# A change to a kernel

A Trainium2 kernel in raw Bass. Each change is traced through the code before it is run; then its result is given, and at the end why.

## The inputs

From the reference program:

~~~python
D_MODEL = 1024
BATCH = 1
SEQ = 128
DEPTH = 1
DEC_BATCH = 1
DEC_SEQ = 512
PAST_LEN = 128
GRID_W = 64
D_CONV = D_MODEL // 2
CONV_GROUPS = 8
CONV_WIDTH = 3
GLA_HEADS = 4
GLA_DV = (D_MODEL - D_CONV) // GLA_HEADS
GLA_DK = GLA_DV // 2
GLA_DK_TOT = GLA_HEADS * GLA_DK
GLA_DV_TOT = GLA_HEADS * GLA_DV
GLA_LOW_RANK = 16
GLA_TAU = 16.0
GLA_CHUNK = 64
N_EXPERTS = 16
EC_CAPACITY_FACTOR = 2
D_EXPERT = 1024
N_MOD = 6
EPS = 1e-6
SPLIT_SIZES = (D_CONV, D_CONV, D_CONV, GLA_DK_TOT, GLA_DK_TOT, GLA_DV_TOT, GLA_DV_TOT, 2 * GLA_LOW_RANK)
P_TOT = 3 * D_CONV + 2 * GLA_DK_TOT + 2 * GLA_DV_TOT + 2 * GLA_LOW_RANK
kernel_name = "hybrid_conv_gla_ec_moe_diffusion_step"
_drawn_inputs = setup_inputs
def setup_inputs(seed: int = 0) -> dict:
    key = jax.random.key(seed)
    ks = jax.random.split(key, 24)
    nrm = lambda k, shape, s: jax.random.normal(k, shape, jnp.float32) * s
    D = D_MODEL
    return {
        "x_prompt": nrm(ks[0], (BATCH, SEQ, D), 1.0),
        "x_sample": nrm(ks[1], (DEC_BATCH, DEC_SEQ, D), 1.0),
        "state_gla_fwd": nrm(ks[2], (DEC_BATCH, DEPTH, GLA_HEADS, GLA_DK, GLA_DV), 0.5),
        "state_gla_bwd": nrm(ks[3], (DEC_BATCH, DEPTH, GLA_HEADS, GLA_DK, GLA_DV), 0.5),
        "c": nrm(ks[4], (DEC_BATCH, D), 1.0),
        "c_ctx": nrm(ks[5], (D,), 1.0),
        "w_mod": nrm(ks[6], (DEPTH, D, N_MOD * D), 0.5 * D ** -0.5),
        "b_mod": nrm(ks[7], (DEPTH, N_MOD * D), 0.02),
        "g_norm1": 1.0 + nrm(ks[8], (DEPTH, D), 0.02),
        "g_norm2": 1.0 + nrm(ks[9], (DEPTH, D), 0.02),
        "w_in": nrm(ks[10], (DEPTH, D, P_TOT), D ** -0.5),
        "w_conv": nrm(ks[11], (DEPTH, CONV_WIDTH, D_CONV), CONV_WIDTH ** -0.5),
        "b_conv": nrm(ks[12], (DEPTH, D_CONV), 0.02),
        "w_a_up_f": nrm(ks[13], (DEPTH, GLA_LOW_RANK, GLA_DK_TOT), GLA_LOW_RANK ** -0.5),
        "b_a_f": 1.0 + nrm(ks[14], (DEPTH, GLA_DK_TOT), 0.5),
        "w_a_up_b": nrm(ks[15], (DEPTH, GLA_LOW_RANK, GLA_DK_TOT), GLA_LOW_RANK ** -0.5),
        "b_a_b": 1.0 + nrm(ks[16], (DEPTH, GLA_DK_TOT), 0.5),
        "g_gla_norm": 1.0 + nrm(ks[17], (DEPTH, GLA_HEADS, GLA_DV), 0.02),
        "w_out": nrm(ks[18], (DEPTH, D, D), D ** -0.5),
        "w_router": nrm(ks[19], (DEPTH, D, N_EXPERTS), D ** -0.5),
        "w_gate": nrm(ks[20], (DEPTH, N_EXPERTS, D, D_EXPERT), D ** -0.5),
        "w_up": nrm(ks[21], (DEPTH, N_EXPERTS, D, D_EXPERT), D ** -0.5),
        "w_down": nrm(ks[22], (DEPTH, N_EXPERTS, D_EXPERT, D), D_EXPERT ** -0.5),
        "g_final": 1.0 + nrm(ks[23], (D,), 0.02),
    }
def setup_inputs(seed=0):
    import zlib
    import numpy as np
    out = dict(_drawn_inputs(seed))
    spreads = {}
    factors = {'state_gla_fwd': 8.0,
     'state_gla_bwd': 8.0,
     'g_norm2': 7.779,
     'b_conv': 8.0,
     'g_gla_norm': 8.0,
     'g_final': 2.898}
    for name, (base, spread) in spreads.items():
        noise = np.random.default_rng([zlib.crc32(name.encode()), seed]).standard_normal(out[name].shape)
        drawn = base * np.exp(spread * noise) if base else spread * noise
        out[name] = __import__('jax').numpy.asarray(drawn.astype(out[name].dtype))
    for name, factor in factors.items():
        out[name] = (out[name] * factor).astype(out[name].dtype)
    return out
~~~

## The kernel

This version passes the check below. Parts that the changes do not touch are left out, as marked.

~~~python
from contextlib import ExitStack
import concourse.bass as bass
from concourse import mybir
F32 = mybir.dt.float32
F32R = mybir.dt.float32r
U32 = mybir.dt.uint32
I32 = mybir.dt.int32
ALU = mybir.AluOpType
ACT = mybir.ActivationFunctionType
AX = mybir.AxisListType
P = 128
D = 1024
KC = D // P
T_LAT, T_CTX = 512, 128
T = T_LAT + T_CTX
NT = T // P
# ... lines 17 to 19 left out
H, DK, DV = 4, 64, 128
C = 64
NCH, NCH_LAT = T // C, T_LAT // C
LR = 16
TAU = 16.0
E = 16
CAP_L, CAP_C = 2 * T_LAT // E, 2 * T_CTX // E
SLOTS = CAP_L + CAP_C
NMOD = 6
EPS = 1e-6
# ... lines 30 to 33 left out
RING_SLOTS = 8
SLOT = 4 * D * 4
RING = 229368 // 32 * 32 - RING_SLOTS * SLOT
A_X = WORK
A_CONST = A_X + 20480
A_G2B = A_CONST + 3680
A_GFIN = A_G2B + 8192
# ... lines 41 to 53 left out
W_HI = W_YT + 20480
W_XR = W_HI + 16384
B_XS = A_P2
B_XT = B_XS + 8192
B_G = B_XT + 6144
# ... lines 59 to 69 stand in the diff
    jobs += ["q0", "q1", "alow", "k0", "k1", "la0", "la1"]
    jobs += ["v0", "v1", "v2", "mod4", "v3", "v4", "ks0", "ks1", "modT4", "la2"]
# ... lines 72 to 85 left out
PLACES = [0, 1, 0, 1, 0, 1, 0, 0, 1, 1, 0, 0, 1, 1, 0, 0, 1, 1, 2, 3]
IN_COLS = {"xb": 0, "xc": 512, "xv": 1024, "qk": 1536, "v": 2048, "og": 2560}
# ... lines 88 to 96 left out
def job(name):
    return JOBS.index(name)
def build(nc, x_prompt, x_sample, s_fwd, s_bwd, c, c_ctx, w_mod, b_mod, g_norm1, g_norm2, w_in, w_conv, b_conv,
# ... lines 100 to 102 left out
    with ctx:
        def at(name, offset, shape, dt=F32):
            return nc.alloc_sbuf_tensor_at(name, shape, dt, offset=offset)
        def sem(name):
            return ctx.enter_context(nc.semaphore(name))
        const_next = [A_CONST]
        def small(name, shape, dt=F32):
            n = 4
            for s in shape[1:]:
                n *= s
            t = at(name, const_next[0], shape, dt)
            const_next[0] += (n + 31) // 32 * 32
            assert const_next[0] <= A_G2B
            return t
        x_sb = at("x_sb", A_X, [P, NT, D])
        ident = small("ident", [P, P])
# ... lines 119 to 121 left out
        scale2 = small("scale2", [P, KC, 2])
        eps_col = small("eps_col", [P, 1])
        one_col = small("one_col", [P, 1])
        rms = small("rms", [P, 6, NT])
        hrms = small("hrms", [P, 6, H])
# ... lines 127 to 133 stand in the diff
        gfin = at("gfin", A_GFIN, [P, D])
        hT = at("hT", R_HLO, [P, KC, T])
# ... lines 136 to 171 left out
        h2T = [at("h2T_0", A_GFIN, [P, KC, P]), at("h2T_1", RING + 4 * SLOT, [P, KC, P])]
        ring = [at(f"ring{i}", RING + i * SLOT, [P, 4, D]) for i in range(RING_SLOTS)]
        xs = at("xs", B_XS, [SLOTS, 2, D])
        xT = at("xT", B_XT, [P, 2, KC, 96])
        act_l = at("act_l", B_G, [P, 512])
# ... lines 177 to 188 stand in the diff
        topv_l = at("topv_l", RTK + 3072, [E, P])
        topv_c = at("topv_c", RTK + 3584, [E, P])
# ... lines 191 to 198 stand in the diff
            xr_ready hT_low hT_high raw_even raw_odd hT_hi_ready hT_ready whi_ready wlo_ready yThi_ready yTlo_ready alow_ready qk_first qk_second abs_ready min_ready softplus_ready cum_ready
            exp_b_ready exp_mb_ready dec_ready diff_ready exp_d_ready ks_ready ksT_ready v_sb_ready xc_ready
            u_ready conv_mid conv_ready ya_ready og_act og_ready kv_ready state_step att_ready o_sq o_norm
# ... lines 202 to 209 stand in the diff
         exp_b_ready, exp_mb_ready, dec_ready, diff_ready, exp_d_ready, ks_ready, ksT_ready, v_sb_ready, xc_ready,
         u_ready, conv_mid, conv_ready, ya_ready, og_act, og_ready, kv_ready, state_step, att_ready, o_sq,
# ... lines 212 to 221 stand in the diff
        hn_out = [sem(f"hn_out{i}") for i in range(2)]
        read_by = {"prm": [(param_ready, 1)], "alow": [(alow_ready, 1)], "pT": [(probsT_ready, 1)]}
# ... lines 224 to 250 left out
        def vec(t):
            return 0 if t < NT - 1 else 1
        def rounded(unit):
            return wo_hi[int(unit[2])] if unit[:2] == "wo" else w_hi
        def tile(t):
            return slice(t * P, (t + 1) * P)
# ... lines 257 to 262 left out
        def result(eng, name):
            eng.wait_ge(job_done, job(name) + 1)
            return pairs[job(name) % 4]
        def halves(ap):
# ... lines 267 to 285 stand in the diff
            def load_unit(n):
                name = UNITS[n]
                place, turns = unit_place(name)
                if turns:
                    last = max(i for i in range(n) if PLACES[i] == place)
                    sp.wait_ge(job_done, job(last_job(UNITS[last])) + 1)
                if name.startswith("mod"):
                    src = w_mod[0, :, 512 * int(name[3:]):512 * (int(name[3:]) + 1)]
                elif name.startswith("wo"):
                    src = w_out[0, :, 512 * int(name[2:]):512 * (int(name[2:]) + 1)]
                else:
                    src = w_in[0, :, IN_COLS[name]:IN_COLS[name] + 512]
                sp.dma_start(p1w[place][:, :, :], src.rearrange("(k p) n -> p k n", p=P)).then_inc(p1_full[place], 16)
            sp.dma_start(param_rows[R_C:R_C + KC, :], c[0].rearrange("(r p) -> r p", p=P)).then_inc(prm_in, 16)
            sp.dma_start(param_rows[R_C + KC:R_C + 2 * KC, :], c_ctx.rearrange("(r p) -> r p", p=P)).then_inc(prm_in, 16)
            sp.dma_start(param_rows[R_GLA:R_GLA + H, :], g_gla_norm[0]).then_inc(prm_in, 16)
            sp.dma_start(param_rows[R_BA:R_BA + H, 0:DK], b_a_f[0].rearrange("(h d) -> h d", d=DK)).then_inc(prm_in, 16)
            sp.dma_start(param_rows[R_BA:R_BA + H, DK:P], b_a_b[0].rearrange("(h d) -> h d", d=DK)).then_inc(prm_in, 16)
            load_unit(0)
            for t in range(NT):
                src = x_sample[0, tile(t), :] if t < NT - 1 else x_prompt[0]
                sp.dma_start(x_sb[:, t, :], src).then_inc(x_in[t], 16)
# ... lines 308 to 312 left out
            sp.wait_ge(decay_zero, 1)
# ... lines 314 to 318 left out
            sp.dma_start(w_router_sb[:, :, :], w_router[0].rearrange("(k p) n -> p k n", p=P)).then_inc(tail_in, 16)
# ... lines 320 to 322 left out
            sp.dma_start(states[0:DK, 0, :, :], s_fwd[0, 0].rearrange("h d v -> d h v")).then_inc(st_in, 16)
            sp.dma_start(states[DK:P, NCH_LAT - 1, :, :], s_bwd[0, 0].rearrange("h d v -> d h v")).then_inc(st_in, 16)
            for n in range(UNITS.index("wo0"), len(UNITS) - 2):
                load_unit(n)
            sp.wait_ge(fin_state, 1)
            sp.dma_start(new_f[0, 0].rearrange("h d v -> d h v"), final_state[0:DK, :, :]).then_inc(state_out, 16)
            sp.dma_start(new_b[0, 0].rearrange("h d v -> d h v"), final_state[DK:P, :, :]).then_inc(state_out, 16)
            def load_expert(e, k):
                for u in range(6):
                    half = u // 2 if u < 4 else u - 4
                    w = (w_gate, w_up)[u % 2] if u < 4 else w_down
                    n = 6 * k + u
                    if n >= RING_SLOTS:
                        if u < 2:
                            sp.wait_ge(d_used, 2 * e - 3 + u)
                        else:
                            sp.wait_ge(gu_used, 2 * e - 1 + (u - 2) // 2)
                    elif n == 0:
                        sp.wait_ge(yb_ready, NT)
                        load_unit(len(UNITS) - 2)
                        load_unit(len(UNITS) - 1)
                        sp.wait_ge(job_done, job("mod10") + 1)
                    elif n == 1:
                        sp.wait_ge(job_done, job("wo4") + 1)
                    elif n == P1_SLOTS[3]:
                        sp.wait_ge(job_done, job("mod11") + 1)
                    elif n == 4:
                        sp.wait_ge(job_done, job("lg3") + 1)
                    elif n == 6:
                        sp.wait_ge(xs_full[0], 16)
                    elif n == 7:
                        sp.wait_ge(state_out, 32)
                        sp.wait_ge(idx_ready, 2)
                    rows = slice(half * 512, (half + 1) * 512)
# ... lines 357 to 365 stand in the diff
            steps = [0]
            def link(ins):
# ... lines 368 to 374 left out
            g.affine_select(out=ident[:, :], in_=ident[:, :], compare_op=ALU.not_equal, fill=1.0, base=0,
                            pattern=[[-1, P]], channel_multiplier=1).then_inc(const_ready, 1)
# ... lines 377 to 382 left out
            link(g.affine_select(out=keep_f[:, :], in_=keep_f[:, :], compare_op=ALU.is_ge, fill=0.0, base=0,
                                 pattern=[[1, P]], channel_multiplier=-1))
# ... lines 385 to 387 left out
            link(g.affine_select(out=keep_b[:, :], in_=keep_b[:, :], compare_op=ALU.is_ge, fill=0.0, base=0,
                                 pattern=[[-1, P]], channel_multiplier=1))
            g.memset(keep_b[C:P, 0:C], 0.0).then_inc(mask_ready, 1)
            pool.wait_ge(mask_ready, 4)
            pool.wait_ge(job_done, job("og3") + 1)
# ... lines 393 to 410 stand in the diff
            steps = [0]
            def link(ins):
# ... lines 413 to 421 left out
            ):
                act.dma_start(param_rows[r0:r0 + src.shape[0], :], src).then_inc(prm_in, 16)
# ... lines 424 to 428 left out
            def mod_row(u):
                pp = result(act, f"mod{u}")
                if u >= 2:
                    act.wait_ge(job_done, job(f"modT{u - 2}") + 1)
                a.activation(mod_rows[:, u % 2, :], pp[:, 0:512], ACT.Copy).then_inc(modrow_ready, 1)
# ... lines 434 to 443 left out
            a.activation(rms[:, 2, :], rms[:, 1, :], ACT.Sqrt).then_inc(root_ready, 1)
# ... lines 445 to 565 left out
            for n in KV_ORDER:
# ... lines 567 to 569 left out
                src = pp[:, 0:512].rearrange("p (h n) -> p h n", h=H)
# ... lines 571 to 580 left out
            def o_square(t):
# ... lines 582 to 584 left out
                a.activation(norm_sq[:, :], pp[:, 0:512], ACT.Square).then_inc(o_sq, 1)
                act.wait_ge(o_mean, t + 1)
                a.activation(hrms[:, 2, :], hrms[:, 1, :], ACT.Sqrt).then_inc(o_root, 1)
            def mixed_hi(t):
                act.wait_ge(yb_ready, t + 1)
                act.wait_ge(ya_ready, CH)
                act.wait_ge(job_done, job("o4" if t < 2 else f"wo{t - 2}") + 1)
                a.activation(yT_hi[:, t % 2, :, :], yT[:, :, tile(t)], ACT.Copy).then_inc(yThi_ready, 1)
# ... lines 593 to 598 left out
            def second_norm(t):
# ... lines 600 to 602 left out
                a.activation(rms[:, 2, t:t + 1], rms[:, 1, t:t + 1], ACT.Sqrt).then_inc(root_ready, 1)
# ... lines 604 to 609 stand in the diff
                    act.wait_ge(job_done, job(f"lg{t - 2}") + 1)
                for k in range(KC // 2):
                    ins = a.activation(h2T[t % 2][:, k, :], pp[:, k * P:(k + 1) * P], ACT.Identity,
                                       bias=mod[:, 3 * KC + k, vec(t):vec(t) + 1],
                                       scale=scale2[:, k, vec(t):vec(t) + 1])
# ... lines 615 to 640 left out
            def expert(e, k):
                act.wait_ge(gul_done, e + 1)
                a.activation(act_l[:, :], gate_ps, ACT.Silu).then_inc(silu_lat, 1)
                act.wait_ge(gu_used, 2 * e + 2)
# ... lines 645 to 670 stand in the diff
            steps = [0]
# ... lines 672 to 677 left out
            def mean_square(cols, ready):
                v.tensor_scalar(rms[:, 1, cols], rms[:, 0, cols], 1.0 / D, EPS, ALU.mult, ALU.add).then_inc(ready, 1)
            def inverse_root(r, cols):
                link(v.reciprocal(r[:, 3, cols], r[:, 2, cols]))
                link(v.tensor_tensor(r[:, 4, cols], r[:, 3, cols], r[:, 3, cols], ALU.mult))
                link(v.tensor_tensor(r[:, 4, cols], r[:, 4, cols], r[:, 1, cols], ALU.mult))
                link(v.tensor_scalar(r[:, 4, cols], r[:, 4, cols], -0.5, 1.5, ALU.mult, ALU.add))
                link(v.tensor_tensor(r[:, 5, cols], r[:, 3, cols], r[:, 4, cols], ALU.mult))
# ... lines 686 to 688 left out
            def modulation(u):
                pp = result(dve, f"modT{u}")
                src = pp[:, 0:512].rearrange("p (j g r) -> p j r g", j=4, g=4)[:, :, 0:2, :]
                cols = slice(4 * u, 4 * u + 4)
                v.tensor_reduce(mod[:, cols, :], src, AX.X, ALU.add).then_inc(mod_sum, 1)
                dve.wait_ge(mod_sum, u + 1)
                v.tensor_tensor(mod[:, cols, :], mod[:, cols, :],
                                param[:, R_BMOD + 4 * u:R_BMOD + 4 * u + 4].unsqueeze(2).to_broadcast([P, 4, 2]),
                                ALU.add).then_inc(mod_ready, 1)
            def scales(dst, chunk, g_row, u):
                dve.wait_ge(mod_ready, u)
                v.scalar_tensor_tensor(out=dst[:, :, :], in0=mod[:, chunk:chunk + KC, :], scalar=1.0,
                                       in1=param[:, g_row:g_row + KC].unsqueeze(2).to_broadcast([P, KC, 2]),
                                       op0=ALU.add, op1=ALU.mult).then_inc(scale_ready, 1)
# ... lines 703 to 857 left out
            def state(n, d):
                rows = slice(0, DK) if d == 0 else slice(DK, P)
                m = n + 1 if d == 0 else n - 1
                last = (n == NCH - 1 and d == 0) or (n == NCH_LAT and d == 1)
                dst = final_state[rows] if last else states[rows, m]
# ... lines 863 to 947 left out
            for t in range(NT):
# ... lines 949 to 952 left out
                for half in range(2):
                    cols = slice(512 * half, 512 * half + 512)
# ... lines 955 to 977 left out
            dve.wait_ge(job_done, job("wo4") + 1)
            link(v.tensor_reduce(smax[:, 0, :], logits[:, :, :], AX.X, ALU.max))
            v.tensor_tensor(probs[:, :, :], logits[:, :, :], smax[:, 0, :].unsqueeze(2).to_broadcast([P, NT, E]),
                            ALU.subtract).then_inc(smax_ready, 1)
# ... lines 982 to 984 left out
            v.tensor_tensor(probs[:, :, :], probs[:, :, :], smax[:, 2, :].unsqueeze(2).to_broadcast([P, NT, E]),
                            ALU.mult).then_inc(probs_ready, 1)
            modulation(11)
            pp = result(dve, "pT")
            v.tensor_copy(probsT[:, :], pp[0:E, 0:T]).then_inc(probsT_ready, 1)
            dve.wait_ge(probsT_ready, 1)
            for lo, hi, cap, top_v, top_i in ((0, T_LAT, CAP_L, topv_l, topi_l), (T_LAT, T, CAP_C, topv_c, topi_c)):
                for r in range(cap // 8):
                    eight = slice(8 * r, 8 * r + 8)
                    link(v.max(top_v[:, eight], probsT[:, lo:hi]))
                    v.max_index(top_i[:, eight], top_v[:, eight], probsT[:, lo:hi])
                    if r < cap // 8 - 1:
                        link(v.match_replace(probsT[:, lo:hi], top_v[:, eight], probsT[:, lo:hi], -1.0))
            link(v.memset(selr[:, 4, SLOTS:], 0.0))
            v.tensor_copy(selr[:, 4, 0:CAP_L], topi_l[:, 0:CAP_L])
# ... lines 1000 to 1026 stand in the diff
                    "p b (k s) -> p b k s", s=SLOTS)[:, :, :, CAP_L:SLOTS]
                dst = xT[:, k % 2, :, CAP_L:SLOTS].rearrange("p (b k) s -> p b k s", b=2)
                by = lambda ap: ap.rearrange("p (b k) v -> p b k v", b=2).to_broadcast([P, 2, 4, CAP_C])
# ... lines 1030 to 1095 stand in the diff
            def unit_wait(name):
                place, turns = unit_place(name)
# ... lines 1098 to 1100 left out
            def end(ins, name):
                assert JOBS[done[0]] == name, (JOBS[done[0]], name)
                done[0] += 1
                ins.then_inc(job_done, 1)
# ... lines 1105 to 1131 left out
            def project(name, unit, j):
                pe.wait_ge(wlo_ready, SPLITS.index((unit, j)) + 1)
                lo = w_lo[unit_place(unit)[0]]
# ... lines 1135 to 1163 left out
            def values(t):
                lo = w_lo[unit_place("v")[0]]
                pp = claim(pe, f"v{t}")
                for s in range(2):
                    pe.wait_ge(wlo_ready, SPLITS.index(("v", 2 * s + 1)) + 1)
                    cols = slice(256 * s, 256 * s + 256)
# ... lines 1170 to 1341 left out
            def turn_tokens(e, k):
                pe.wait_ge(xs_full[k % 2], 16 * (e // 2 + 1))
                if k > 0:
                    pe.wait_ge(xT_lat, e)
                    pe.wait_ge(xT_ctx, 2 * e)
# ... lines 1347 to 1360 stand in the diff
                count = 16 * (n // RING_SLOTS + 1)
# ... lines 1362 to 1370 stand in the diff
                    pe.wait_ge(aT_ready, e)
                    pe.wait_ge(aTc_ready, e)
                for half in range(2):
                    wg, wu = weights(e, k, 2 * half), weights(e, k, 2 * half + 1)
                    for j in range(4):
                        kk = 4 * half + j
                        for ps, w in ((gate_ps, wg), (up_ps, wu)):
                            for n in range(2):
                                ins = mm(ps[64 * n:64 * n + 64, :], xt[:, kk, 0:CAP_L], w[:, j, n * 512:(n + 1) * 512],
# ... lines 1380 to 1392 stand in the diff
                        kk = 4 * half + j
                        for g in range(4):
                            n, w = g % 2, (wg, wu)[g // 2]
                            ins = mm(ctx_ps[32 * g:32 * g + 32, :], xt[:, kk, CAP_L:96], w[:, j, n * 512:(n + 1) * 512],
                                     start=kk == 0, stop=kk == KC - 1)
                        if half == 1 and j == 2:
                            pe.wait_ge(act_l_ready, e + 1)
                            for jl in range(4):
# ... lines 1401 to 1421 stand in the diff
                                ins.then_inc(dl_done, 1)
                        if fh == 0 and j == 1:
                            pe.wait_ge(act_c_ready, e + 1)
                            for jc in range(4):
                                ins = turn(ctx_ps[:, tile(jc)], act_c[:, tile(jc)], ident[:, :])
# ... lines 1427 to 1450 stand in the diff
_OUTS = [(1, T_CTX, D), (1, T_LAT, D), (1, 1, H, DK, DV), (1, 1, H, DK, DV)]
def kernel(**inputs):
# ... lines 1453 to 1466 left out
~~~

## The check

Each version is built for the chip and then run in the instruction-level simulator with its race detector on. The run must end, and the outputs must be finite and agree with the reference within bounds. A version can fail by a data race, a semaphore race, a deadlock, NaN or inf, wrong values, a read of memory that it has not written, or a refusal by the build. The simulator fills memory that was never written with NaN and refuses most reads of bytes that still belong to an earlier tile. The race detector takes semaphore waits and drains, with what follows from them, as order. Queue order serves between TensorE's matmuls and transposes, except in the row-tile case below; on another engine it does not order a compute instruction's write after an earlier compute instruction's read, whatever the distance. It also counts as data races, when nothing orders them, two engines on one PSUM bank and 32-partition quadrant, reads included; two matmuls from different row tiles of one tiling mode into one bank and quadrant; and two Pool instructions in which different Q7 cores both read or both write the same 16 partitions, the cores being counted from each operand's start partition. A wait on an engine's compute instruction covers its earlier compute instructions. Most reads of SBUF or PSUM bytes last written under another tensor's name are refused, padding included.

## Change 1, to the kernel above

~~~diff
--- before.py
+++ after.py
@@ -59,11 +59,17 @@
 B_GC = B_G + 2048
 B_AT = B_GC + 2048
 B_ATC = B_AT + 2048
-B_Y = B_ATC + 1024
-B_YH = B_Y + 8192
-B_OH = B_YH + 8192
-B_IOTA = B_OH + 5120
-assert B_IOTA + 2048 <= RING and W_XR + 8192 <= RING
+B_YL = B_ATC + 1024
+B_YC = B_YL + 4096
+B_XGL = B_YC + 2048
+B_XGC = B_XGL + 2048
+B_G2L = B_XGC + 1024
+B_G2C = B_G2L + 2048
+B_GFL = B_G2C + 1024
+B_GFC = B_GFL + 2048
+B_ADD = B_GFC + 1024
+assert B_ADD + 1024 <= RING and W_XR + 8192 <= RING
+PAD = 32
 def first_phase_jobs():
     jobs = ["prm", "mod0", "mod1", "modT0"] + [f"xT{t}" for t in range(NT)]
     jobs += ["mod2", "modT1", "modT2", "mod3", "modT3"]
@@ -127,7 +133,10 @@
         dec = small("dec", [P, H, NCH])
         smax = small("smax", [P, 3, NT])
         gather_idx = small("gather_idx", [P, E], U32)
-        pair_cols = small("pair_cols", [P, 8, E // 2])
+        row_l = small("row_l", [P, E], U32)
+        row_c = small("row_c", [P, E], U32)
+        gain = small("gain", [P, 2, E])
+        last = small("last", [P, 6, 2])
         logits = small("logits", [P, NT, E])
         w_router_sb = small("w_router_sb", [P, KC, E])
         gate2b = at("gate2b", A_G2B, [P, 2, D])
@@ -177,12 +186,16 @@
         act_c = at("act_c", B_GC, [P, 512])
         aT = at("aT", B_AT, [P, 4, P])
         aTc = at("aTc", B_ATC, [P, 4, 64])
-        y_f = at("y_f", B_Y, [P, 2, 2, 512])
-        y_lo = at("y_lo", B_Y, [P, 2, 2, 512], F32R)
-        y_hi = at("y_hi", B_YH, [P, 2, 2, 512], F32R)
-        oh_l = at("oh_l", B_OH, [P, 2, 512], F32R)
-        oh_c = at("oh_c", B_OH + 4096, [P, 2, P], F32R)
-        iota_f = at("iota_f", B_IOTA, [P, 512])
+        y_l = at("y_l", B_YL, [P, 2, 512])
+        y_c = at("y_c", B_YC, [P, 2, 256])
+        left_l = at("left_l", B_XGL, [P, 512])
+        left_c = at("left_c", B_XGC, [P, 256])
+        gate_l = at("gate_l", B_G2L, [P, 512])
+        gate_c = at("gate_c", B_G2C, [P, 256])
+        gfin_l = at("gfin_l", B_GFL, [P, 512])
+        gfin_c = at("gfin_c", B_GFC, [P, 256])
+        add_l = at("add_l", B_ADD, [P, P])
+        add_c = at("add_c", B_ADD + 512, [P, P])
         RTK = RING + 7 * SLOT
         probs = at("probs", RTK, [P, NT, E])
         probsT = at("probsT", RTK + 512, [E, T])
@@ -191,8 +204,11 @@
         topi_l = at("topi_l", RTK + 4096, [E, P], U32)
         topi_c = at("topi_c", RTK + 4608, [E, P], U32)
         selr = at("selr", RTK + 5120, [E, 5, P])
+        pad_rows = at("pad_rows", RTK + 7680, [E, P])
         hn = nc.dram_tensor("hn", [T, D], F32, kind="Internal").ap()
-        square_out = at("square_out", RING, [P, 2, D])
+        sum_l = nc.dram_tensor("sum_l", [T_LAT, D], F32, kind="Internal").ap()
+        sum_c = nc.dram_tensor("sum_c", [T_CTX + PAD, D], F32, kind="Internal").ap()
+        xs_square = at("xs_square", RING + (6 * (E - 1) + 6) % RING_SLOTS * SLOT, [P, 2, D])
         pairs = [ctx.enter_context(nc.psum_tensor(f"pair{i}", [P, 2 * 512], F32)) for i in range(4)]
         names = """job_done prm_in tail_in st_in const_ready mask_ready param_ready silu_ready o_sum o_mean o_root
             silu_zero decay_zero modrow_ready mod_sum mod_ready scale_ready ss_ready mean_ready root_ready
@@ -202,8 +218,9 @@
             yb_ready g1_ready g2_ready wo_half wo_read x2_ready h2_low h2_high lg_ready exp_ready
             smax_ready probs_ready probsT_ready selr_ready idx_ready state_out fin_state dve_chain act_chain
             pool_chain gu_used dl_done d_used xTp_done xT_lat xT_ctx xT_zero gul_done silu_lat silu_ctx act_l_ready
-            act_c_ready aTp_l aTp_c aT_ready aTc_ready y_read yhi_ready ylo_ready oh_ready sc_done sc_added
-            fss_ready fmean_ready froot_ready gfin_in fin_ready fin_out iota_ready""".split()
+            act_c_ready aTp_l aTp_c aT_ready aTc_ready yl_ready yc_ready yl_added yc_added sums_in
+            left_in last_ready last_sq last_sum last_mean last_root last_out tables_ready pad_ready
+            fss_ready fmean_ready froot_ready gfin_in fin_ready fin_out""".split()
         (job_done, prm_in, tail_in, st_in, const_ready, mask_ready, param_ready, silu_ready, o_sum, o_mean, o_root,
          silu_zero, decay_zero, modrow_ready, mod_sum, mod_ready, scale_ready, ss_ready, mean_ready, root_ready,
          xr_ready, hT_low, hT_high, raw_even, raw_odd, hT_hi_ready, hT_ready, whi_ready, wlo_ready, yThi_ready, yTlo_ready, alow_ready, qk_first, qk_second, abs_ready, min_ready, softplus_ready, cum_ready,
@@ -212,10 +229,11 @@
          o_norm, yb_ready, g1_ready, g2_ready, wo_half, wo_read, x2_ready, h2_low, h2_high, lg_ready,
          exp_ready, smax_ready, probs_ready, probsT_ready, selr_ready, idx_ready, state_out, fin_state, dve_chain,
          act_chain, pool_chain, gu_used, dl_done, d_used, xTp_done, xT_lat, xT_ctx, xT_zero, gul_done, silu_lat, silu_ctx,
-         act_l_ready, act_c_ready, aTp_l, aTp_c, aT_ready, aTc_ready, y_read, yhi_ready, ylo_ready, oh_ready,
-         sc_done, sc_added, fss_ready, fmean_ready, froot_ready, gfin_in, fin_ready, fin_out,
-         iota_ready) = [sem(n) for n in names]
+         act_l_ready, act_c_ready, aTp_l, aTp_c, aT_ready, aTc_ready, yl_ready, yc_ready, yl_added, yc_added, sums_in,
+         left_in, last_ready, last_sq, last_sum, last_mean, last_root, last_out, tables_ready, pad_ready,
+         fss_ready, fmean_ready, froot_ready, gfin_in, fin_ready, fin_out) = [sem(n) for n in names]
         x_in = [sem(f"x_in{t}") for t in range(NT)]
+        sums_back = [sem(f"sums_back{t}") for t in range(NT)]
         p1_full = [sem(f"p1_full{i}") for i in range(4)]
         w_full = [sem(f"w_full{i}") for i in range(RING_SLOTS)]
         xs_full = [sem(f"xs_full{i}") for i in range(2)]
@@ -267,19 +285,13 @@
             return ap.rearrange("p (s n) -> p s n", s=2)[:, :, 0:HALF]
         def split(ap):
             return ap.rearrange("p (s n) -> p s n", s=2)
-        def body_loop(eng, expert):
-            for e in range(E):
-                expert(e, e)
         gate_ps, up_ps = pairs[0][:, 0:512], pairs[0][:, 512:1024]
         ctx_ps, sc_ps = pairs[1][:, 0:512], pairs[1][:, 512:1024]
         y_ps = [pairs[3][:, 0:512], pairs[3][:, 512:1024]]
-        sc_banks = [sc_ps, y_ps[0], y_ps[1]]
-        SC = 2 * NT
+        rows_l, rows_c = (r.rearrange("t (b n) -> (t b) n", b=b) for r, b in ((sum_l, 2), (sum_c, 4)))
         def xT_ps(kk):
             o = kk // 4 * 512 + kk % 4 * SLOTS
             return pairs[2][:, o:o + SLOTS]
-        FINAL_GROUPS = ((0, 3), (3, NT))
-        LAST_OF_GROUP = [hi - 1 for _, hi in FINAL_GROUPS]
         block = ctx.enter_context(nc.Block())
         @block.sync
         def _(sp):
@@ -357,9 +369,20 @@
                     src = w[0, e, rows, :]
                     sp.dma_start(ring[n % RING_SLOTS][:, :, :], src.rearrange("(k p) n -> p k n", p=P)
                                  ).then_inc(w_full[n % RING_SLOTS], 16)
-            body_loop(sp, load_expert)
+            for e in range(E - 1):
+                load_expert(e, e)
             sp.dma_start(gfin[:, :], g_final.partition_broadcast(P)).then_inc(gfin_in, 16)
+            load_expert(E - 1, E - 1)
+            sp.wait_ge(yl_added, 16 * (E - 1))
+            sp.wait_ge(yc_added, 16 * (E - 1))
+            for t in range(NT):
+                sp.dma_start(x_sb[:, t, :], sum_l[tile(t), :] if t < NT - 1 else sum_c[0:P, :]).then_inc(sums_back[t], 16)
+            for t in range(NT):
+                sp.wait_ge(fin_ready, t + 1)
+                dst = y_sample[0, tile(t), :] if t < NT - 1 else y_prompt[0]
+                sp.dma_start(dst, x_sb[:, t, :]).then_inc(fin_out, 16)
             sp.wait_ge(fin_out, 16 * NT)
+            sp.wait_ge(last_out, 32)
         @block.gpsimd
         def _(pool):
             g = nc.gpsimd
@@ -393,18 +416,52 @@
             for b in range(2):
                 g.memset(att_sb[b][:, :, :, :], 0.0).then_inc(mask_ready, 1)
             pool.wait_ge(mask_ready, 6)
+            pool.wait_ge(job_done, job("wo4") + 1)
+            pool.wait_ge(state_out, 32)
+            g.iota(pad_rows[:, :].rearrange("e (b s) -> e b s", s=32), pattern=[[1, 4], [4, 32]], base=4 * (T_CTX - CAP_C) + 4 * CAP_C,
+                   channel_multiplier=0, allow_small_or_imprecise_dtypes=True).then_inc(pad_ready, 1)
             pool.wait_ge(idx_ready, 1)
             pool.wait_ge(hn_out[0], 48)
             pool.wait_ge(hn_out[1], 32)
-            for e in range(E):
+            def gather(e):
                 if e >= 2:
                     pool.wait_ge(xTp_done, e - 1)
                 g.indirect_dma_start(xs[:, e % 2, :], None, hn[:, :],
                                      bass.IndirectOffsetOnAxis(ap=gather_idx[0:SLOTS, e:e + 1], axis=0)
                                      ).then_inc(xs_full[e % 2], 16)
-                if e == 1:
-                    g.iota(iota_f[:, :], pattern=[[1, 512]], base=0, channel_multiplier=0,
-                           allow_small_or_imprecise_dtypes=True).then_inc(iota_ready, 1)
+            def add_rows(e):
+                pool.wait_ge(yl_ready, e + 1)
+                if e:
+                    pool.wait_ge(yl_added, 16 * e)
+                g.indirect_dma_start(rows_l, bass.IndirectOffsetOnAxis(ap=row_l[:, e:e + 1], axis=0), y_l[:, e % 2, :], None,
+                                     compute_op=ALU.add).then_inc(yl_added, 16)
+                pool.wait_ge(yc_ready, e + 1)
+                if e:
+                    pool.wait_ge(yc_added, 16 * e)
+                g.indirect_dma_start(rows_c, bass.IndirectOffsetOnAxis(ap=row_c[:, e:e + 1], axis=0), y_c[:, e % 2, :], None,
+                                     compute_op=ALU.add).then_inc(yc_added, 16)
+            gather(0)
+            gather(1)
+            pool.wait_ge(idx_ready, 2)
+            pool.wait_ge(sums_in, 16 * (NT + 1))
+            for e in range(E - 1):
+                if e + 2 < E:
+                    gather(e + 2)
+                add_rows(e)
+            pool.wait_ge(yl_added, 16 * (E - 1))
+            pool.wait_ge(yc_added, 16 * (E - 1))
+            g.indirect_dma_start(left_l[:, :], None, rows_l,
+                                 bass.IndirectOffsetOnAxis(ap=row_l[:, E - 1:E], axis=0)).then_inc(left_in, 16)
+            g.indirect_dma_start(left_c[:, :], None, rows_c,
+                                 bass.IndirectOffsetOnAxis(ap=row_c[:, E - 1:E], axis=0)).then_inc(left_in, 16)
+            pool.wait_ge(fin_out, 16 * NT)
+            pool.wait_ge(last_ready, 2)
+            g.indirect_dma_start(y_sample[0].rearrange("t (b n) -> (t b) n", b=2),
+                                 bass.IndirectOffsetOnAxis(ap=row_l[:, E - 1:E], axis=0), y_l[:, (E - 1) % 2, :], None
+                                 ).then_inc(last_out, 16)
+            g.indirect_dma_start(y_prompt[0].rearrange("t (b n) -> (t b) n", b=4),
+                                 bass.IndirectOffsetOnAxis(ap=row_c[:, E - 1:E], axis=0), y_c[:, (E - 1) % 2, :], None,
+                                 bounds_check=4 * T_CTX - 1, oob_is_err=False).then_inc(last_out, 16)
         @block.scalar
         def _(act):
             a = nc.scalar
@@ -604,6 +661,9 @@
             def store_rows(t):
                 act.wait_ge(xr_ready, NT + t + 1)
                 act.dma_start(hn[tile(t), :], xr[:, t % 2, :]).then_inc(hn_out[t % 2], 16)
+                act.dma_start(sum_l[tile(t), :] if t < NT - 1 else sum_c[0:P, :], x_sb[:, t, :]).then_inc(sums_in, 16)
+                if t == NT - 1:
+                    act.dma_start(sum_c[P:P + PAD, :], x_sb[0:PAD, t, :]).then_inc(sums_in, 16)
             def h2_turn(t):
                 pp = result(act, f"x2T{t}")
                 if t >= 2:
@@ -645,26 +705,23 @@
                 a.activation(act_c[64:P, :], ctx_ps[0:64, :], ACT.Silu).then_inc(silu_ctx, 1)
                 if k < E - 1:
                     tokens(e + 1, k + 1)
-                if k % 2 == 1:
-                    for kind in range(2):
-                        act.wait_ge(y_read, 4 * e + 2 + 2 * kind)
-                        a.activation(y_hi[:, kind, :, :], y_f[:, kind, :, :], ACT.Copy).then_inc(yhi_ready, 1)
+                if e == E - 1:
+                    for t in range(NT):
+                        act.wait_ge(sums_back[t], 16)
+                        if t >= 2:
+                            act.wait_ge(fss_ready, t - 1)
+                        a.activation(xs_square[:, t % 2, :], x_sb[:, t, :], ACT.Square, accum_out=rms[:, 0, t:t + 1]
+                                     ).then_inc(fss_ready, 1)
+                    act.wait_ge(fmean_ready, 1)
+                    a.activation(rms[:, 2, :], rms[:, 1, :], ACT.Sqrt).then_inc(froot_ready, 1)
             tokens(0, 0)
-            body_loop(act, expert)
-            for t in range(NT):
-                act.wait_ge(sc_added, SC * (E // 2 - 1) + 2 * t + 2)
-                if t >= 2:
-                    act.wait_ge(fss_ready, t - 1)
-                a.activation(square_out[:, t % 2, :], x_sb[:, t, :], ACT.Square, accum_out=rms[:, 0, t:t + 1]
-                             ).then_inc(fss_ready, 1)
-                if t in LAST_OF_GROUP:
-                    cols = slice(*FINAL_GROUPS[LAST_OF_GROUP.index(t)])
-                    act.wait_ge(fmean_ready, LAST_OF_GROUP.index(t) + 1)
-                    a.activation(rms[:, 2, cols], rms[:, 1, cols], ACT.Sqrt).then_inc(froot_ready, 1)
-            for t in range(NT):
-                act.wait_ge(fin_ready, t + 1)
-                dst = y_sample[0, tile(t), :] if t < NT - 1 else y_prompt[0]
-                act.dma_start(dst, x_sb[:, t, :]).then_inc(fin_out, 16)
+            for e in range(E):
+                expert(e, e)
+            act.wait_ge(last_ready, 1)
+            a.activation(left_l[:, :], y_l[:, (E - 1) % 2, :], ACT.Square, accum_out=last[:, 0, 0:1])
+            a.activation(left_c[:, :], y_c[:, (E - 1) % 2, :], ACT.Square, accum_out=last[:, 0, 1:2]).then_inc(last_sq, 1)
+            act.wait_ge(last_mean, 1)
+            a.activation(last[:, 2, :], last[:, 1, :], ACT.Sqrt).then_inc(last_root, 1)
         @block.vector
         def _(dve):
             v = nc.vector
@@ -1000,27 +1057,22 @@
             v.tensor_scalar(selr[:, 4, CAP_L:SLOTS], topi_c[:, 0:CAP_C], float(T_LAT), None, ALU.add
                             ).then_inc(selr_ready, 1)
             four = lambda ap: ap.rearrange("e (b s) -> e b s", s=32)
-            v.memset(selr[:, 0:2, :], 0.0)
-            v.memset(selr[:, 2, :], -1.0)
+            dve.wait_ge(pad_ready, 1)
+            v.tensor_copy(selr[:, 2, :], pad_rows[:, :])
             link(v.memset(selr[:, 3, :], 0.0))
             pp = result(dve, "ixT")
             v.tensor_copy(gather_idx[0:SLOTS, :], pp[0:SLOTS, 0:E]).then_inc(idx_ready, 1)
             for b in range(2):
-                v.tensor_copy(selr[:, 0, b * CAP_L:(b + 1) * CAP_L], topi_l[:, 0:CAP_L])
+                v.tensor_scalar(selr[:, 0, b * CAP_L:(b + 1) * CAP_L], topi_l[:, 0:CAP_L], 2.0, float(b), ALU.mult, ALU.add)
                 v.tensor_copy(selr[:, 1, b * CAP_L:(b + 1) * CAP_L], topv_l[:, 0:CAP_L])
-            v.tensor_copy(four(selr[:, 2, :])[:, :, 0:CAP_C],
-                          topi_c[:, 0:CAP_C].unsqueeze(1).to_broadcast([E, 4, CAP_C]))
+            for b in range(4):
+                v.tensor_scalar(selr[:, 2, 32 * b:32 * b + CAP_C], topi_c[:, 0:CAP_C], 4.0, float(b), ALU.mult, ALU.add)
             v.tensor_copy(four(selr[:, 3, :])[:, :, 0:CAP_C],
                           topv_c[:, 0:CAP_C].unsqueeze(1).to_broadcast([E, 4, CAP_C])).then_inc(selr_ready, 1)
             pp = result(dve, "pcT")
-            src = pp[:, 0:4 * E].rearrange("p (q n two) -> p q n two", q=4, two=2)
-            dst = pair_cols[:, :, :].rearrange("p (q o) n -> p q o n", o=2)
-            v.tensor_copy(dst[0:64, :, 0, :], src[0:64, :, :, 0])
-            v.tensor_copy(dst[0:64, :, 1, :], src[0:64, :, :, 1])
-            v.tensor_copy(dst[64:P, :, 0, :], src[64:P, :, :, 1])
-            v.tensor_copy(dst[64:P, :, 1, :], src[64:P, :, :, 0]).then_inc(idx_ready, 1)
-            def col(q, o, pair):
-                return pair_cols[:, 2 * q + o, pair:pair + 1]
+            v.tensor_copy(row_l[:, :], pp[:, 0:E])
+            v.tensor_copy(row_c[:, :], pp[:, 2 * E:3 * E]).then_inc(idx_ready, 1)
+            v.tensor_copy(gain[:, :, :], pp[:, 0:4 * E].rearrange("p (q o e) -> p q o e", q=2, o=2)[:, :, 1, :])
             def tokens(e, k):
                 dve.wait_ge(xT_lat, e + 1)
                 src = pairs[2][:, :].rearrange("p (b n) -> p b n", b=2)[:, :, 0:4 * SLOTS].rearrange(
@@ -1030,66 +1082,76 @@
                 v.tensor_tensor(dst, src, by(scale2[:, :, 1:2]), ALU.mult).then_inc(xT_ctx, 1)
                 dve.wait_ge(xT_ctx, 2 * e + 1)
                 v.tensor_tensor(dst, dst, by(mod[:, 3 * KC:4 * KC, 1:2]), ALU.add).then_inc(xT_ctx, 1)
-            def add_back(base, n):
-                t, half = n // 2, n % 2
-                cols = slice(half * 512, (half + 1) * 512)
-                dve.wait_ge(sc_done, base + n + 1)
-                v.tensor_tensor(x_sb[:, t, cols], x_sb[:, t, cols], sc_banks[n % 3], ALU.add).then_inc(sc_added, 1)
+            def scaled(e, kind):
+                y, ps, row = ((y_l, y_ps[0], gate_l), (y_c, y_ps[1][:, 0:256], gate_c))[kind]
+                return v.scalar_tensor_tensor(out=y[:, e % 2, :], in0=ps, scalar=gain[:, kind, e:e + 1], in1=row[:, :],
+                                              op0=ALU.mult, op1=ALU.mult)
             def expert(e, k):
-                q = k % 2
-                if q == 0 and k > 0:
-                    for n in range(6):
-                        add_back(5 * e - SC, n)
                 dve.wait_ge(silu_lat, e + 1)
                 v.tensor_tensor(act_l[:, :], act_l[:, :], up_ps, ALU.mult).then_inc(act_l_ready, 1)
-                if q == 0 and k > 0:
-                    for n in range(6, 8):
-                        add_back(5 * e - SC, n)
                 dve.wait_ge(aTp_l, e + 1)
                 v.tensor_copy(aT[:, :, :], gate_ps.rearrange("p (j n) -> p j n", j=4)).then_inc(aT_ready, 1)
                 dve.wait_ge(silu_ctx, e + 1)
                 v.tensor_tensor(act_c[0:64, :], act_c[64:P, :], ctx_ps[64:P, :], ALU.mult).then_inc(act_c_ready, 1)
-                if q == 0 and k > 0:
-                    for n in range(8, SC):
-                        add_back(5 * e - SC, n)
                 dve.wait_ge(aTp_c, e + 1)
                 v.tensor_copy(aTc[:, :, :], ctx_ps.rearrange("p (j n) -> p j n", j=4)[:, :, 0:64]).then_inc(aTc_ready, 1)
                 if k < E - 1:
                     tokens(e + 1, k + 1)
-                pair = k // 2
-                if q == 0:
-                    dve.wait_ge(iota_ready, 1)
-                    for o in range(2):
-                        v.tensor_scalar(oh_l[:, o, :], iota_f[:, :], col(0, o, pair), None, ALU.is_equal)
-                        ins = v.tensor_scalar(oh_c[:, o, :], iota_f[:, 0:P], col(2, o, pair), None, ALU.is_equal)
-                    ins.then_inc(oh_ready, 1)
-                for kind in range(2):
-                    dve.wait_ge(*((dl_done, e + 1) if kind == 0 else (d_used, 2 * e + 2)))
-                    for half in range(2):
-                        r = 64 * (half ^ q)
-                        v.scalar_tensor_tensor(out=y_f[r:r + 64, kind, half, :], in0=y_ps[kind][r:r + 64, :],
-                                               scalar=col(2 * kind + 1, half, pair)[r:r + 64],
-                                               in1=gate2b[r:r + 64, kind, half * 512:(half + 1) * 512],
-                                               op0=ALU.mult, op1=ALU.mult).then_inc(y_read, 1)
-                    if q == 1:
-                        dve.wait_ge(yhi_ready, 2 * pair + kind + 1)
-                        v.tensor_tensor(y_lo[:, kind, :, :], y_f[:, kind, :, :], y_hi[:, kind, :, :].bitcast(F32),
-                                        ALU.subtract).then_inc(ylo_ready, 1)
+                else:
+                    finish_rows()
+                dve.wait_ge(dl_done, e + 1)
+                if 2 <= e < E - 1:
+                    dve.wait_ge(yl_added, 16 * (e - 1))
+                scaled(e, 0).then_inc(yl_ready, 1)
+                dve.wait_ge(d_used, 2 * e + 2)
+                if 2 <= e < E - 1:
+                    dve.wait_ge(yc_added, 16 * (e - 1))
+                scaled(e, 1).then_inc(yc_ready, 1)
+            def finish_rows():
+                dve.wait_ge(fss_ready, NT)
+                mean_square(slice(0, NT), fmean_ready)
+                dve.wait_ge(froot_ready, 1)
+                inverse_root(rms, slice(0, NT))
+                dve.wait_ge(gfin_in, 16)
+                for t in range(NT):
+                    v.scalar_tensor_tensor(out=x_sb[:, t, :], in0=x_sb[:, t, :], scalar=rms[:, 5, t:t + 1],
+                                           in1=gfin[:, :], op0=ALU.mult, op1=ALU.mult).then_inc(fin_ready, 1)
+            def spread(dst_l, dst_c, row):
+                for b in range(2):
+                    v.tensor_copy(dst_l[64 * b:64 * b + 64, :], row(0)[64 * b:64 * b + 64, 512 * b:512 * b + 512])
+                for b in range(4):
+                    ins = v.tensor_copy(dst_c[32 * b:32 * b + 32, :], row(1)[32 * b:32 * b + 32, 256 * b:256 * b + 256])
+                return ins
             dve.wait_ge(g2_ready, 2)
             v.memset(xT[:, :, :, SLOTS:96], 0.0).then_inc(xT_zero, 1)
             tokens(0, 0)
-            body_loop(dve, expert)
-            for n in range(SC):
-                add_back(SC * (E // 2 - 1), n)
-            dve.wait_ge(gfin_in, 16)
-            for i, (lo, hi) in enumerate(FINAL_GROUPS):
-                dve.wait_ge(fss_ready, hi)
-                mean_square(slice(lo, hi), fmean_ready)
-                dve.wait_ge(froot_ready, i + 1)
-                inverse_root(rms, slice(lo, hi))
-                for t in range(lo, hi):
-                    v.scalar_tensor_tensor(out=x_sb[:, t, :], in0=x_sb[:, t, :], scalar=rms[:, 5, t:t + 1],
-                                           in1=gfin[:, :], op0=ALU.mult, op1=ALU.mult).then_inc(fin_ready, 1)
+            for b in range(2):
+                v.tensor_copy(add_l[64 * b:64 * b + 64, :].rearrange("p (c n) -> p c n", c=2),
+                              ident[64 * b:64 * b + 64, 64 * b:64 * b + 64].unsqueeze(1).to_broadcast([64, 2, 64]))
+            for b in range(4):
+                v.tensor_copy(add_c[32 * b:32 * b + 32, :].rearrange("p (c n) -> p c n", c=4),
+                              ident[32 * b:32 * b + 32, 32 * b:32 * b + 32].unsqueeze(1).to_broadcast([32, 4, 32]))
+            spread(gate_l, gate_c, lambda kind: gate2b[:, kind, :]).then_inc(tables_ready, 1)
+            dve.wait_ge(tables_ready, 1)
+            for e in range(E):
+                if e == E - 1:
+                    dve.wait_ge(gfin_in, 16)
+                    spread(gfin_l, gfin_c, lambda kind: gfin).then_inc(tables_ready, 1)
+                expert(e, e)
+            dve.wait_ge(left_in, 32)
+            dve.wait_ge(yl_ready, E)
+            v.tensor_tensor(y_l[:, (E - 1) % 2, :], y_l[:, (E - 1) % 2, :], left_l[:, :], ALU.add)
+            dve.wait_ge(yc_ready, E)
+            v.tensor_tensor(y_c[:, (E - 1) % 2, :], y_c[:, (E - 1) % 2, :], left_c[:, :], ALU.add).then_inc(last_ready, 1)
+            dve.wait_ge(last_sum, 1)
+            v.tensor_scalar(last[:, 1, :], sc_ps[:, 0:4:3], 1.0 / D, EPS, ALU.mult, ALU.add).then_inc(last_mean, 1)
+            dve.wait_ge(last_root, 1)
+            inverse_root(last, slice(0, 2))
+            dve.wait_ge(tables_ready, 2)
+            for kind, (y, row) in enumerate(((y_l, gfin_l), (y_c, gfin_c))):
+                ins = v.scalar_tensor_tensor(out=y[:, (E - 1) % 2, :], in0=y[:, (E - 1) % 2, :],
+                                             scalar=last[:, 5, kind:kind + 1], in1=row[:, :], op0=ALU.mult, op1=ALU.mult)
+            ins.then_inc(last_ready, 1)
         @block.tensor
         def _(pe):
             mm, turn = nc.tensor.matmul, nc.tensor.transpose
@@ -1347,14 +1409,6 @@
                 for kk in range(KC):
                     ins = turn(xT_ps(kk), xs[:, k % 2, tile(kk)], ident[0:SLOTS, 0:SLOTS])
                 ins.then_inc(xTp_done, 1)
-            def scatter(base, n):
-                t, half = n // 2, n % 2
-                kind = vec(t)
-                if n >= 3:
-                    pe.wait_ge(sc_added, base + n - 2)
-                oh = oh_l[:, half, tile(t)] if kind == 0 else oh_c[:, half, :]
-                mm(sc_banks[n % 3], oh, y_hi[:, kind, half, :], start=True, stop=False)
-                mm(sc_banks[n % 3], oh, y_lo[:, kind, half, :], start=False, stop=True).then_inc(sc_done, 1)
             def weights(e, k, u):
                 n = 6 * k + u
                 slot = n % RING_SLOTS
@@ -1362,9 +1416,6 @@
                 pe.wait_ge(w_full[slot], count)
                 return ring[slot]
             def expert(e, k):
-                q = k % 2
-                add = q == 0 and k > 0
-                base = 5 * e - SC
                 xt = xT[:, k % 2]
                 pe.wait_ge(xT_lat, e + 1)
                 if k > 0:
@@ -1380,13 +1431,6 @@
                                          start=kk == 0, stop=kk == KC - 1)
                     if half == 1:
                         ins.then_inc(gul_done, 1)
-                    if add:
-                        if half == 0:
-                            pe.wait_ge(ylo_ready, e)
-                            pe.wait_ge(oh_ready, base // SC + 1)
-                            pe.wait_ge(y_read, 4 * e)
-                        for n in ((0, 1, 2), (6, 7))[half]:
-                            scatter(base, n)
                     if half == 0:
                         pe.wait_ge(xT_ctx, 2 * e + 2)
                     for j in range(4):
@@ -1401,21 +1445,17 @@
                                 turned = turn(gate_ps[:, tile(jl)], act_l[:, tile(jl)], ident[:, :])
                             turned.then_inc(aTp_l, 1)
                     ins.then_inc(gu_used, 1)
-                    if add:
-                        for n in ((3, 4, 5), (8, 9))[half]:
-                            scatter(base, n)
                 if k < E - 1:
                     turn_tokens(e + 1, k + 1)
                 pe.wait_ge(aT_ready, e + 1)
                 if k > 0:
-                    pe.wait_ge(y_read, 4 * e)
-                if add:
-                    pe.wait_ge(sc_added, base + 8)
+                    pe.wait_ge(yl_ready, e)
+                    pe.wait_ge(yc_ready, e)
                 for fh in range(2):
                     wd = weights(e, k, 4 + fh)
                     for j in range(4):
                         for n in range(2):
-                            r = 64 * (n ^ q)
+                            r = 64 * n
                             ins = mm(y_ps[0][r:r + 64, :], aT[:, j, 64 * fh:64 * fh + 64], wd[:, j, n * 512:(n + 1) * 512],
                                      start=fh == 0 and j == 0, stop=fh == 1 and j == 3)
                             if fh == 1 and j == 3 and n == 1:
@@ -1427,24 +1467,19 @@
                             ins.then_inc(aTp_c, 1)
                     if fh == 0:
                         pe.wait_ge(aTc_ready, e + 1)
-                        if add:
-                            pe.wait_ge(sc_added, base + SC)
                     for j in range(4):
-                        for n in range(2):
-                            r = 64 * (n ^ q) + 32 * (j % 2)
-                            ins = mm(y_ps[1][r:r + 32, :], aTc[:, j, 32 * fh:32 * fh + 32],
-                                     wd[:, j, n * 512:(n + 1) * 512], start=fh == 0 and j < 2, stop=fh == 1 and j >= 2)
+                        for b in range(4):
+                            ins = mm(y_ps[1][32 * b:32 * b + 32, 0:256], aTc[:, j, 32 * fh:32 * fh + 32],
+                                     wd[:, j, 256 * b:256 * b + 256], start=fh == 0 and j == 0, stop=fh == 1 and j == 3)
                     ins.then_inc(d_used, 1)
             pe.wait_ge(xT_zero, 1)
             turn_tokens(0, 0)
-            body_loop(pe, expert)
-            pe.wait_ge(ylo_ready, E - 1)
-            for n in range(SC):
-                if n == 2:
-                    pe.wait_ge(y_read, 4 * E)
-                if n == 8:
-                    pe.wait_ge(ylo_ready, E)
-                scatter(SC * (E // 2 - 1), n)
+            for e in range(E):
+                expert(e, e)
+            pe.wait_ge(tables_ready, 1)
+            pe.wait_ge(last_sq, 1)
+            mm(sc_ps[:, 0:2], add_l[:, :], last[:, 0, :], start=True, stop=True)
+            mm(sc_ps[:, 2:4], add_c[:, :], last[:, 0, :], start=True, stop=True).then_inc(last_sum, 1)
 _INS = ["x_prompt", "x_sample", "state_gla_fwd", "state_gla_bwd", "c", "c_ctx", "w_mod", "b_mod", "g_norm1", "g_norm2",
         "w_in", "w_conv", "b_conv", "w_a_up_f", "b_a_f", "w_a_up_b", "b_a_b", "g_gla_norm", "w_out", "w_router",
         "w_gate", "w_up", "w_down", "g_final"]
~~~

### Trace

**1. Hunks in order.**
- Layout: y_f/y_hi/y_lo, one-hots and iota go; y_l, y_c, left_*, gate_*, gfin_*, add_* take B_YL..B_ADD. PAD=32.
- Constants: pair_cols goes; row_l, row_c, gain, last come.
- pad_rows in ring slot 7; DRAM sum_l, sum_c; xs_square in a ring slot.
- Semaphores: seven names leave, fourteen and five sums_back come.
- SP: gfin load before expert 15, sums reloaded into x_sb, outputs stored.
- Pool: pad iota, gathers, accumulating scatters, last gather and scatter.
- ACT: stores x_sb to sums; final squares inside expert 15; tail squares.
- DVE: index rows, scaled, finish_rows, spread tables, tail.
- PE: scatter matmuls go; y_ps[1] in four column quarters; two tail matmuls.

**2. Space.** The B chain adds 4096+2048+2048+1024+2048+1024+2048+1024+1024 = 16384 bytes, where the old one took 23552. Constants go from 256 to 64+64+128+64 = 320 bytes, 64 more. Printed constants total 512+64+32+32+128+96+160+64+64+320+320+512 = 2304 of 3680; lines 119 to 121 are left out, so the rest cannot be totalled. The tuple of semaphores matches `names` in order.

**3. Are the pad indices in range and unique?** Base is 4·112+64 = 512; value 512+b+4s, s≤31, b≤3, so at most 639. `sum_c` has 160 rows, hence 640 quarter rows. Real indices are 4i+b ≤ 511. All 128 of one DMA are distinct, which matters since the Trainium skill on DMA says a duplicate in one accumulating scatter loses an addend. Latent indices 2i+b reach 1023 of 1024. Pads are filled by `sum_c[P:P + PAD, :]`, so the later gather reads written bytes.

**4. pad_rows bytes.** selr ends at RTK+5120+2560 = RTK+7680, where pad_rows begins. Pool writes after job wo4 and state_out 32; DVE reads after pad_ready; the slot-7 load waits idx_ready 2, later on DVE than that read. Could DVE and Pool block each other? Pool's waits there concern earlier work; ixT needs selr_ready 1, raised before `dve.wait_ge(pad_ready, 1)`. No cycle in what is printed. Who used those 512 bytes earlier stands in left-out lines.

**5. selr.** Row 0 and row 1 are wholly covered by two 64-wide writes, so the removed memset is not missed. Row 2 is copied, then overwritten in 16 of every 32; the linked memset of row 3 lies between and its wait covers the copy. Row 3 is zeroed first. gain takes o=1 of (q o e), that is rows 1 and 3; row_c takes 2E:3E, row 2. This agrees.

**6. gain reads pcT's PSUM after idx_ready 2.** Can PE overwrite that pair meanwhile? `pe.wait_ge(xT_zero, 1)` precedes turn_tokens(0,0), and xT_zero is raised by a later DVE instruction, whose wait covers the copy. That closes the expert phase. The scalar read by scaled comes after DVE's wait on its own xT_ctx.

**7. sum_l and sum_c.** Six DMAs raise sums_in to 96 and Pool waits 16·(5+1) = 96 before the first add. They read x_sb after the second norm's xr_ready. The next x_sb write is SP's reload, after yl_added 240, hence after sums_in.

**8. Scatter loop.** e=0: gather(2) needs xTp_done 1; add needs yl_ready 1. e=7: waits yl_added 112, the seven earlier adds, so one accumulate is in flight per tensor, as that page's warning on accumulates needs. e=14: no gather, the counts end at 240. DVE reuses y_l[e%2] after yl_added 16(e-1), the add of e-2. At e=15 that wait is skipped; is buffer 1 free? finish_rows waits fss_ready 5, from ACT after sums_back, issued after both counts reach 240. Closed by that chain.

**9. Can expert 15 deadlock?** DVE stops in finish_rows after aTc. ACT needs gu_used 32, which PE gives after act_l_ready 16, already issued. SP's loads of expert 15 wait at most d_used 28 and gu_used 30; then yl_added 240 needs scaled(14), already past on DVE. PE's down phase needs yl_ready 15. Progress is free. Pool's next add is only up to e=14.

**10. xs_square.** (96)%8 = 0: slot 0, last loaded as n=88, down half 0 of expert 14. yc_added 240 follows yc_ready 15, after d_used 30, so PE has finished reading. 8192 bytes fit in 16384. From t=2 the wait fss_ready t-1 frees the half. gfin overlays h2T_0, whose logits precede the experts.

**11. y_ps[1].** Block b writes partitions 32b..32b+31, columns 0:256, from `wd[:, j, 256 * b:256 * b + 256]`. Start occurs at fh=0, j=0 for each b. Do four open groups in one bank clear each other? The Trainium skill on PSUM puts the zero region at bank × written quadrants, and these are four distinct quadrants. All use K=128, so no different row tiles. Eight matmuls per quarter cover features 512fh+128j+p, matching aTc. PE waits yl_ready and yc_ready e before rewriting; DVE reads y_ps[0] while PE writes another bank.

**12. Tables.** gate_l rows 64b take columns 512b of kind 0; gate_c rows 32b take 256b of kind 1, matching the blocks. Old readers of that region are behind xT_lat 1, which follows PE's earlier jobs, and the hn stores that Pool awaited. DVE waits tables_ready 1 before scaled. gfin's spread waits gfin_in; that load needs nothing of expert 15.

**13. Tail.** Expert 15's sums are gathered after 240, read only beside SP's reload. DVE adds after left_in 32 and its own yl_ready/yc_ready 16. ACT overwrites left_l after last_ready 1, whose instruction is the second of the two adds. add_l joins partitions equal mod 64, add_c mod 32. Columns 0 and 3 of sc_ps hold latent col 0 and context col 1; `0:4:3` picks exactly these. The second start clears bits, not data. PE's last_sq wait covers both squares. The mean is ordered to DVE's root step through last_mean and last_root. The final y multiply follows the links and ACT's reads.

**14. Output overwrite.** Pool waits fin_out 80 and last_ready 2 before scattering, so plain stores of those rows have landed. Pads ≥512 exceed bounds 511 and are dropped by `oob_is_err=False`. SP waits last_out 32 at the end. Pad slots have gain 0 and zeroed tokens, so all stay finite.

**15. Operands.** Pool touches only SBUF and DRAM; accumulate and indirect are issued from it. In the hunks, two-SBUF DVE inputs start at partition 0. A name `last` is also a local in load_unit and state, inside their own functions.

**16. Weighing.** No fault was found in the printed lines. The riskiest access is y_l buffer 1 at expert 15 without an explicit wait; `dve.wait_ge(fss_ready, NT)` closes it through SP's wait on yl_added. What remains is the pad_rows bytes' earlier owner and the constants' total. The forecast is a pass.

Verdict before the run: it passes the check (chance of passing: 80 in 100).

### Result

The version passed the check. It also gave the right result on a Trainium2 chip.

## Why change 1 passed

A near version failed with a semaphore race:

~~~text
SemaphoreRace: Activation (I-1346) waits for semaphore $199 sums_back >= 16, which can be met by SP (I-409) (incremented it to 16) and also by SP (I-413) (incremented it to 80): on hardware the wait may pass after either.
~~~

From that version to this one:

~~~diff
--- before.py
+++ after.py
@@ -220,5 +220,5 @@
             pool_chain gu_used dl_done d_used xTp_done xT_lat xT_ctx xT_zero gul_done silu_lat silu_ctx act_l_ready
             act_c_ready aTp_l aTp_c aT_ready aTc_ready yl_ready yc_ready yl_added yc_added sums_in
-            sums_back left_in last_ready last_sq last_sum last_mean last_root last_out tables_ready pad_ready
+            left_in last_ready last_sq last_sum last_mean last_root last_out tables_ready pad_ready
             fss_ready fmean_ready froot_ready gfin_in fin_ready fin_out""".split()
         (job_done, prm_in, tail_in, st_in, const_ready, mask_ready, param_ready, silu_ready, o_sum, o_mean, o_root,
@@ -231,7 +231,8 @@
          act_chain, pool_chain, gu_used, dl_done, d_used, xTp_done, xT_lat, xT_ctx, xT_zero, gul_done, silu_lat, silu_ctx,
          act_l_ready, act_c_ready, aTp_l, aTp_c, aT_ready, aTc_ready, yl_ready, yc_ready, yl_added, yc_added, sums_in,
-         sums_back, left_in, last_ready, last_sq, last_sum, last_mean, last_root, last_out, tables_ready, pad_ready,
+         left_in, last_ready, last_sq, last_sum, last_mean, last_root, last_out, tables_ready, pad_ready,
          fss_ready, fmean_ready, froot_ready, gfin_in, fin_ready, fin_out) = [sem(n) for n in names]
         x_in = [sem(f"x_in{t}") for t in range(NT)]
+        sums_back = [sem(f"sums_back{t}") for t in range(NT)]
         p1_full = [sem(f"p1_full{i}") for i in range(4)]
         w_full = [sem(f"w_full{i}") for i in range(RING_SLOTS)]
@@ -376,5 +377,5 @@
             sp.wait_ge(yc_added, 16 * (E - 1))
             for t in range(NT):
-                sp.dma_start(x_sb[:, t, :], sum_l[tile(t), :] if t < NT - 1 else sum_c[0:P, :]).then_inc(sums_back, 16)
+                sp.dma_start(x_sb[:, t, :], sum_l[tile(t), :] if t < NT - 1 else sum_c[0:P, :]).then_inc(sums_back[t], 16)
             for t in range(NT):
                 sp.wait_ge(fin_ready, t + 1)
@@ -707,5 +708,5 @@
                 if e == E - 1:
                     for t in range(NT):
-                        act.wait_ge(sums_back, 16 * (t + 1))
+                        act.wait_ge(sums_back[t], 16)
                         if t >= 2:
                             act.wait_ge(fss_ready, t - 1)
~~~

The easiest break is the reload of the sums into `x_sb`. SP issues five DMAs in a row with no wait between them, and Activation squares each tile as it lands. In this version tile t's DMA does `.then_inc(sums_back[t], 16)` and Activation does `act.wait_ge(sums_back[t], 16)`. Only one DMA increments each semaphore, so 16 means that this tile has landed whole.

The near version put all five on one `sums_back` and waited for `16 * (t + 1)`. Its message names that wait at `sums_back >= 16`, which SP I-409 can meet (to 16) and SP I-413 too (to 80). The DMAs finish in no fixed order, so 16 does not identify tile 0.

The deciding rule is in the message. The Trainium skill on DMA gives the same one for hardware: a DMA's engines finish independently, early completions of a later DMA can fill the count, and each in-flight slot needs its own semaphore. It reports stale reads from such sharing on trn2.

The other shared DMA counts of the new path, `sums_in` at `16 * (NT + 1)` = 96, `left_in` at 32, `fin_out` at `16 * NT` = 80 and `last_out` at 32, are awaited only at their full totals. `yl_added` and `yc_added` have one DMA in flight each.

The trace in hindsight. The pass was foreseen, but the place the near version broke was not examined: step 1 lists "five sums_back" and step 8 uses "from ACT after sums_back" without asking whether one DMA alone can meet each wait. Step 8 does decide the accumulates (112 before e=7, 240 at the end) and the reuse of y_l at expert 15, and step 9 the absence of a cycle there. Step 16 ranks y_l buffer 1 as riskiest; the chain it names holds.

The pass settles, for the simulator, step 2's constants total and step 4's earlier owner of the pad_rows bytes. Step 5's ordering by `link`, and step 7's view of when `x_sb` is final, rested on left-out lines. The chip run gave the right result.

To carry over. Where a change issues several DMAs without waits between them and consumes each as it lands, check that each partial wait can be met by one DMA only. A shared semaphore is sound there when awaited at the full total.
